# A change to a kernel

A Trainium2 kernel in Tile. Each change is traced through the code before it is run; then its result is given, and at the end why.

## The inputs

From the reference program:

~~~python
D_MODEL = 1024
BATCH = 1
SEQ = 512
DEPTH = 2
DEC_BATCH = 8
DEC_SEQ = 4
PAST_LEN = 1024
PAGE_SIZE = 128
N_HEADS_RET = 4
HD_RET = 128
D_RET = N_HEADS_RET * HD_RET
N_HEADS_ATT = 8
HD_ATT = 64
D_ATT = N_HEADS_ATT * HD_ATT
D_MIX = D_RET + D_ATT
D_IN = 4 * D_RET + 3 * D_ATT
SPLITS = (D_RET, 2 * D_RET, 3 * D_RET, 4 * D_RET, 4 * D_RET + D_ATT, 4 * D_RET + 2 * D_ATT)
DIL_PATTERNS = ((128, 1), (512, 4), (2048, 16))
WIN_MAX = 2048
RET_CHUNK = 128
D_FF = 2816
CONV_W = 3
ROPE_THETA = 10000.0
EPS = 1e-6
kernel_name = "hybrid_retention_dilated_attn_convffn_step"
_drawn_inputs = setup_inputs
def setup_inputs(seed: int = 0) -> dict:
    key = jax.random.key(seed)
    ks = jax.random.split(key, 20)
    f32 = jnp.float32
    nrm = lambda k, shape, scale: scale * jax.random.normal(k, shape, f32)
    w_ctx = min(WIN_MAX, PAST_LEN)
    return {
        "x_prompt": nrm(ks[0], (BATCH, SEQ, D_MODEL), 1.0),
        "x_sample": nrm(ks[1], (DEC_BATCH, DEC_SEQ, D_MODEL), 1.0),
        "cache_win_k": nrm(ks[2], (DEPTH, DEC_BATCH, w_ctx, N_HEADS_ATT, HD_ATT), 1.0),
        "cache_win_v": nrm(ks[3], (DEPTH, DEC_BATCH, w_ctx, N_HEADS_ATT, HD_ATT), 1.0),
        "state_ret": nrm(ks[4], (DEPTH, DEC_BATCH, N_HEADS_RET, HD_RET, HD_RET), 0.5),
        "state_conv": nrm(ks[5], (DEPTH, DEC_BATCH, CONV_W - 1, 2 * D_FF), 0.5),
        "norm1_w": 1.0 + nrm(ks[6], (DEPTH, D_MODEL), 0.02),
        "w_in": nrm(ks[7], (DEPTH, D_MODEL, D_IN), D_MODEL ** -0.5),
        "ret_gn_w": 1.0 + nrm(ks[8], (DEPTH, D_RET), 0.02),
        "w_out": nrm(ks[9], (DEPTH, D_MIX, D_MODEL), D_MIX ** -0.5),
        "norm2_w": 1.0 + nrm(ks[10], (DEPTH, D_MODEL), 0.02),
        "w_up": nrm(ks[11], (DEPTH, D_MODEL, 2 * D_FF), D_MODEL ** -0.5),
        "conv_w": nrm(ks[12], (DEPTH, CONV_W, 2 * D_FF), CONV_W ** -0.5),
        "conv_b": nrm(ks[13], (DEPTH, 2 * D_FF), 0.02),
        "w_down": nrm(ks[14], (DEPTH, D_FF, D_MODEL), D_FF ** -0.5),
        "final_norm_w": 1.0 + nrm(ks[15], (D_MODEL,), 0.02),
    }
def setup_inputs(seed=0):
    import zlib
    import numpy as np
    out = dict(_drawn_inputs(seed))
    spreads = {}
    factors = {'ret_gn_w': 4.656, 'final_norm_w': 8.177, 'conv_b': 4.267}
    for name, (base, spread) in spreads.items():
        noise = np.random.default_rng([zlib.crc32(name.encode()), seed]).standard_normal(out[name].shape)
        drawn = base * np.exp(spread * noise) if base else spread * noise
        out[name] = __import__('jax').numpy.asarray(drawn.astype(out[name].dtype))
    for name, factor in factors.items():
        out[name] = (out[name] * factor).astype(out[name].dtype)
    return out
~~~

## The kernel

This version passes the check below. Parts that the changes do not touch are left out, as marked.

~~~python
from contextlib import ExitStack
import numpy as np
import concourse.bass as bass
import concourse.tile as tile
from concourse import mybir
from concourse._compat import with_exitstack
F32 = mybir.dt.float32
F32R = mybir.dt.float32r
AF = mybir.ActivationFunctionType
OP = mybir.AluOpType
PSUM = bass.MemoryType.PSUM
DEPTH, D, SEQ, NB, T = 2, 1024, 512, 8, 4
PAST = 1024
NT = SEQ + NB * T
HC = NT // 2
PC = SEQ // 2
SC = NB * T // 2
KB = D // 128
ZB = 28
FB = 22
GROUPS = ((0, 5), (5, 10), (10, 14), (14, 18), (18, 22))
EPS = 1e-6
NEG = -1e30
BLK = 562
NBLK = 51
DECAY = [float(np.exp(np.float32(128.0) * np.log1p(-np.exp2(np.float32(-5.0 - h))))) for h in range(4)]
DECAY_S = [float(np.exp(np.float32(4.0) * np.log1p(-np.exp2(np.float32(-5.0 - h))))) for h in range(4)]
CONST = {}
_at = 0
for _n, _w in (("ident", 128), ("pbias", 512), ("sbias", 640), ("nbias", 64), ("dmask", 512), ("qdec", 512),
               ("kdec", 4), ("dmask_s", 128), ("kdec_s", 4), ("qdec_s", 16), ("own", 8)):
    CONST[_n] = (_at, _w)
    _at += _w
NCONST = _at
P_CONV, P_NORM, P_GN = 0, 352, 392
NPAR = 400
SEM = {"pe": 0.22, "act": 0.2, "dve": 0.14, "pool": 0.08, "sp": 0.1}
def need(kind, *aps, banks=0):
    return kind, aps, banks
def free_size(ap):
    n = 1
    for d in ap.shape[1:]:
        n *= d
    return n
class Clock:
    def __init__(self):
        self.now = dict.fromkeys(SEM, 0.0)
        self.dma = 0.0
        self.wrote, self.used = {}, {}
    @staticmethod
    def key(ap):
        return ap.tensor.name
    def when(self, eng, aps):
        t = 0.0
        for ap in aps:
            e, end = self.wrote.get(self.key(ap), (eng, 0.0))
            t = max(t, end if e == eng else end + SEM[eng])
        return t
    def issue(self, eng, outs, ins, cost):
        t = max(self.now[eng], self.when(eng, ins))
        for o in outs:
            for e, end in (self.wrote.get(self.key(o), (eng, 0.0)), self.used.get(self.key(o), (eng, 0.0))):
                if e != eng:
                    t = max(t, end + SEM[eng])
        end = t + cost
        self.now[eng] = end
        for i in ins:
            self.used[self.key(i)] = (eng, end)
        for o in outs:
            self.wrote[self.key(o)] = (eng, end)
class Engine:
    def __init__(self, clock, kind, eng):
        self.clock, self.kind, self.eng = clock, kind, eng
    def __getattr__(self, method):
        f = getattr(self.eng, method)
        def call(*args, **kw):
            aps = [a for a in args if isinstance(a, bass.AP)]
            named = {k: a for k, a in kw.items() if isinstance(a, bass.AP)}
            outs, ins = aps[:1], aps[1:] + [a for k, a in named.items() if k != "accum_out"]
            if "accum_out" in named:
                outs.append(named["accum_out"])
            if method == "tensor_tensor_reduce":
                outs.append(ins.pop())
            self.charge(method, outs, ins, args, kw)
            return f(*args, **kw)
# ... lines 86 to 112 left out
PACE = 0.4
URGENT = ("evac", "norm", "tail", "ffn", "feed")
class Stream:
    def __init__(self, clock, share):
        self.clock = clock
        self.credit = 0.0
        self.share = share
        self.gens = []
        self.banks = 4
        self.block = 0
    def spawn(self, gen, name, first=None):
        g = [gen, name, first or need("if", lambda: True)]
        if name == "norm":
            self.gens.insert(0, g)
        else:
            self.gens.append(g)
    def _run(self, g):
        t = self.clock.now["pe"]
        try:
            g[2] = next(g[0])
        except StopIteration:
            self.gens.remove(g)
        self.credit -= self.clock.now["pe"] - t
    def _ready(self, g, now):
        kind, aps, banks = g[2]
        if kind == "if":
            return aps[0]()
        if banks > self.banks:
            return False
        if kind == "pe":
            return self.clock.when(kind, aps) <= now
        idle = g[1] in URGENT or self.clock.now[kind] <= now + 0.6
        return idle and self.clock.when(kind, aps) <= now + 0.25
    def one(self, gated):
# ... lines 147 to 157 left out
        return piece is not None
    def pump(self, cost=0.0):
        self.credit = min(self.credit + self.share * cost, 4.0)
        while self.one(True):
            pass
    def before(self, aps):
        while self.clock.when("pe", aps) > self.clock.now["pe"] and self.one(False):
            pass
    def until(self, cond):
        while not cond():
            if not self.one(False):
                wait = [g for g in self.gens if g[2][0] != "if" and g[2][2] <= self.banks]
                self._run(min(wait, key=lambda g: self.clock.when(g[2][0], g[2][1])))
    def drain(self, name):
        self.until(lambda: not any(g[1].startswith(name) for g in self.gens))
@with_exitstack
def trunk(ctx: ExitStack, tc: tile.TileContext, xin, w_in, w_out, w_up, w_down, kc, vc, s0, sctx_d, params_d,
# ... lines 175 to 177 left out
    pe, act, dve, pool, sp = (Engine(clock, k, e) for k, e in (
        ("pe", nc.tensor), ("act", nc.scalar), ("dve", nc.vector), ("pool", nc.gpsimd), ("sp", nc.sync)))
    cpool = ctx.enter_context(tc.tile_pool(name="consts", bufs=1))
    wpool = ctx.enter_context(tc.tile_pool(name="weights", bufs=1))
    work = ctx.enter_context(tc.tile_pool(name="work", bufs=1))
    psum = ctx.enter_context(tc.tile_pool(name="psum", bufs=1, space=PSUM))
    ctx.enter_context(tc.manual_schedule())
    st = Stream(clock, 0.8)
    uid = [0]
    def name(s):
        uid[0] += 1
        return f"{s}_{uid[0]}"
    def blk(shape, dt=F32, s="b"):
        return work.tile(shape, dt, name=name(s), tag="blk", bufs=NBLK)
    def PE(*aps, banks=0):
        return need("pe", *aps, banks=banks)
    def EW(eng, *aps):
        return need(eng, *aps)
    def IF(f):
        return need("if", f)
    def store(dst, src):
        def gen():
            sp.dma_start(dst, src)
            return
            yield
        st.spawn(gen(), "store", EW("sp", src))
    rot = {}
    def rotate(t, tag, bufs):
        ends = rot.setdefault(tag, [])
        if len(ends) >= bufs:
            old = clock.key(ends[len(ends) - bufs])
            last = max(clock.used.get(old, ("pe", 0.0)), clock.wrote.get(old, ("pe", 0.0)), key=lambda v: v[1])
            clock.used[clock.key(t)] = last
        ends.append(t)
        return t
    def sec(shape):
        st.banks -= 1
        return psum.tile(shape, F32, name=name("sec"), tag="sec", bufs=4)
    def done(n=1):
        st.banks += n
    def small(shape, s, bufs):
        return work.tile(shape, F32, name=name(s), tag=s, bufs=bufs)
    main = []
    halves = []
    def add_block(src, nk, rhs, evac, pre=None):
        i = len(main)
        parts = [(0, nk)] if nk <= 4 else [(0, (nk + 1) // 2), ((nk + 1) // 2, nk)]
        main.append(dict(src=src, nk=nk, rhs=rhs, evac=evac, pre=pre, first=len(halves), parts=parts))
        for a, b in parts:
            halves.append((i, a, b))
    raw, split = {}, {}
    def load_w(s):
        if s < len(halves):
            i, a, b = halves[s]
            raw[s] = rotate(wpool.tile([128, b - a, 128], F32, name=name("raw"), tag="raw", bufs=6), "raw", 6)
            sp.dma_start(raw[s], main[i]["src"][:, a:b, :])
    def split_w(s):
        if s < len(halves):
            i, a, b = halves[s]
            if i >= len(main) - KB:
                hi, lo = (blk([128, b - a, 128], F32R, n) for n in ("wh", "wl"))
            else:
                hi, lo = (rotate(wpool.tile([128, b - a, 128], F32R, name=name(n), tag=n, bufs=5), n, 5)
                          for n in ("wh", "wl"))
            w = raw.pop(s)
            act.activation(hi, w, AF.Copy)
            dve.tensor_sub(lo, w, hi.bitcast(F32))
            split[s] = (hi, lo)
    x = [cpool.tile([128, 2, HC], F32, name=f"x{n}") for n in range(KB)]
    par = cpool.tile([128, NPAR], F32, name="par")
    ones = cpool.tile([128, 128], F32, name="ones")
    eps = cpool.tile([128, 1], F32, name="eps")
    cst = cpool.tile([128, NCONST], F32, name="cst")
    C = {n: cst[:, a:a + w] for n, (a, w) in CONST.items()}
    ident = C["ident"]
    def load_consts():
        sp.dma_start(cst, consts_d)
    evacs = []
    def main_bank():
        st.until(lambda: len(evacs) < 2)
        return rotate(psum.tile([128, 2, 512], F32, name=name("ps"), tag="main", bufs=2), "main", 2)
    class Norm:
        def __init__(self, idx):
            self.idx = idx
            self.h, self.l = [], []
            self.acc = self.rstd = None
        def weight(self, n):
            return par[:, P_NORM + self.idx * 8 + n:P_NORM + self.idx * 8 + n + 1]
        def feed(self, n):
            if n == 0:
                act.preload_act_table_set("natural_log_exp_and_others")
            sq = blk([128, 2, HC], F32, "sq")
            if n == KB - 1:
                act.activation(sq, x[n], AF.Square)
            w = self.weight(n)
            h = blk([128, 2, HC], F32R, "xh")
            l = blk([128, 2, HC], F32R, "xl")
            act.activation(h, x[n], AF.Copy, scale=w)
            dve.scalar_tensor_tensor(l, x[n], w, h.bitcast(F32), op0=OP.mult, op1=OP.subtract)
            self.h.append(h)
            self.l.append(l)
            if n < KB - 1:
                act.activation(sq, x[n], AF.Square)
            self.add(n, sq)
        def later(self, n):
            def gen():
                self.feed(n)
                return
                yield
            st.spawn(gen(), "feed", EW("act", x[n]))
        def ready(self, n=KB):
            st.until(lambda: len(self.h) >= n)
        def add(self, n, sq):
            if n == 0:
                self.acc = sq
            else:
                (dve if n == KB - 1 else pool).tensor_add(self.acc, self.acc, sq)
        def rsqrt(self, c, ps, r, v, t):
            act.activation(r[:, c], ps[:, :HC], AF.Ln, bias=eps, scale=1.0 / D)
            act.activation(r[:, c], r[:, c], AF.Exp, scale=-0.5)
            dve.tensor_scalar(v[:, c], ps[:, :HC], -0.5 / D, -0.5 * EPS, op0=OP.mult, op1=OP.add)
            yield EW("dve", r)
            dve.tensor_mul(t[:, c], r[:, c], r[:, c])
            yield EW("dve", t)
            dve.tensor_mul(t[:, c], t[:, c], v[:, c])
            yield EW("dve", t)
            dve.scalar_tensor_tensor(r[:, c], t[:, c], 1.5, r[:, c], op0=OP.add, op1=OP.mult)
        def finish(self):
            yield IF(lambda: len(self.h) == KB)
            yield PE(self.acc, banks=2)
            ps = [sec([128, 512]) for c in range(2)]
            for c in range(2):
                pe.matmul(ps[c][:, :HC], lhsT=ones, rhs=self.acc[:, c, :], start=True, stop=True)
            self.acc = None
            r, v, t = (blk([128, 2, HC], F32, s) for s in ("rstd", "var", "tmp"))
            for c in range(2):
                yield EW("act", ps[c])
                yield from self.rsqrt(c, ps[c], r, v, t)
                done()
            self.rstd = r
    class Last(Norm):
        def part(self, n, c, ps):
            if n == 0:
                if c == 0:
                    act.preload_act_table_set("natural_log_exp_and_others")
                self.parts, self.out, self.sq = 0, [], {}
            if n % 2 == 0:
                self.out.append(blk([128, 2, HC], F32, "yo"))
            xc, o = x[n][:, c], self.out[-1]
            dve.tensor_add(xc, xc, ps)
            st.spawn(self.square(n, c, xc, o), "feed", EW("act", xc))
            if n == KB - 1:
                st.spawn(self.tail(c, self.out), "tail")
        def square(self, n, c, xc, o):
            sq = blk([128, HC], F32, "sq")
            act.activation(sq, xc, AF.Square)
            act.activation(o[:, n % 2], xc, AF.Copy, scale=self.weight(n))
            if n == 0:
                self.acc = sq
            elif n < KB - 2:
                (dve if c else pool).tensor_add(self.acc, self.acc, sq)
            else:
                self.sq[n] = sq
            self.parts += 1
            return
            yield
        def tail(self, c, out):
            yield IF(lambda: self.parts >= KB - 2)
            yield PE(self.acc, banks=1)
            p = sec([128, 512])
            pe.matmul(p[:, :HC], lhsT=ones, rhs=self.acc, start=True, stop=False)
            for n in (KB - 2, KB - 1):
                yield IF(lambda: n in self.sq)
                yield PE(self.sq[n])
                pe.matmul(p[:, :HC], lhsT=ones, rhs=self.sq[n], start=False, stop=n == KB - 1)
            yield EW("act", p)
            r, v, t = (blk([128, 1, HC], F32, s) for s in ("rstd", "var", "tmp"))
            yield from self.rsqrt(0, p, r, v, t)
            done()
            for m in (0, 2, 1, 3):
                yield EW("dve", r)
                (pool if m == 1 or c == 0 else dve).tensor_mul(out[m], out[m], r.to_broadcast([128, 2, HC]))
                sp.dma_start(y_o[c, :, 2 * m:2 * m + 2], out[m])
    norms = [[Norm(0), Norm(2)], [Norm(1), Norm(3)], [Last(4)]]
    def rhs_of(norm):
        def get(k):
            norm.ready(k + 1)
            return norm.h[k], norm.l[k]
        return get
    def two(ap, w):
        return ap.rearrange("p (c n) -> p c n", c=2)
    def scaled_out(ps, rstd, dst):
        dve.tensor_mul(two(dst[:, 0:SEQ], PC), ps[:, :, 0:PC], rstd[:, :, 0:PC])
        dve.tensor_mul(two(dst[:, SEQ:NT], SC), ps[:, :, PC:HC], rstd[:, :, PC:HC])
    def rotary_out(ps, cos, sin, half, dst):
        a = blk([128, 2, HC], F32, "ra")
        b = blk([128, 2, HC], F32, "rb")
        dve.tensor_mul(a, ps[:, :, :HC], cos)
        for q in range(0, 128, 2 * half):
            lo, hi = slice(q, q + half), slice(q + half, q + 2 * half)
            dve.tensor_mul(b[lo], ps[hi, :, :HC], sin[hi])
            dve.tensor_mul(b[hi], ps[lo, :, :HC], sin[lo])
        pool.tensor_add(two(dst[:, 0:SEQ], PC), a[:, :, 0:PC], b[:, :, 0:PC])
        pool.tensor_add(two(dst[:, SEQ:NT], SC), a[:, :, PC:HC], b[:, :, PC:HC])
    def rsqrt_small(out, var, n):
        v = small([128, n], "rsv", 2)
        t = small([128, n], "rst", 2)
        act.activation(out, var, AF.Ln, bias=eps)
        act.activation(out, out, AF.Exp, scale=-0.5)
        dve.tensor_scalar(v, var, -0.5, -0.5 * EPS, op0=OP.mult, op1=OP.add)
        yield EW("dve", out)
        dve.tensor_mul(t, out, out)
        dve.tensor_mul(t, t, v)
        dve.scalar_tensor_tensor(out, t, 1.5, out, op0=OP.add, op1=OP.mult)
    def lazy(evac, norm):
        def start(ps):
            def gen():
                yield IF(lambda: norm.rstd is not None)
                yield EW("dve", ps, norm.rstd)
                evac(ps)
                evacs.pop(0)
            evacs.append(ps)
            st.spawn(gen(), "evac")
        return start
    class Layer:
        pass
    def rope_tables(L, l, first):
        def load():
            tabs = []
            for j in (first, first + 1):
                t = blk([128, 2, HC], F32, "rope")
                sp.dma_start(t, rope_d[:, j])
                tabs.append(t)
            L.tab[first] = tabs
        return load
    def fold_tables(L, first, norm):
        for t in L.tab[first]:
            pool.tensor_mul(t, t, norm.rstd)
    def att_pair(L, l, hp):
        q, k, v = L.qa[hp], L.ka[hp], L.va[hp]
        yield PE(v, banks=2)
        ps = sec([128, 4, 128])
# ... lines 420 to 425 left out
        vt = blk([128, 4, 128], F32, "vt")
        act.activation(vt, ps, AF.Copy)
        act.activation(L.vs[:, hp * 128:(hp + 1) * 128], ps2, AF.Copy)
        done(2)
        qs, ks = [], []
        kl = blk([128, SEQ], F32R, "kl")
        for s in range(2):
            r, o = slice(64 * s, 64 * s + 64), slice(64 - 64 * s, 128 - 64 * s)
            kk, qq = blk([128, SEQ], F32R, "kk"), blk([128, SEQ], F32R, "qq")
            yield EW("act", q, k)
            act.activation(qq[r], q[r, :SEQ], AF.Copy)
            act.activation(kk[r], k[r, :SEQ], AF.Copy)
            act.activation(kk[o], k[r, :SEQ], AF.Copy)
            yield EW("dve", qq, kk)
            dve.tensor_sub(qq[o], q[r, :SEQ], qq[r].bitcast(F32))
            dve.tensor_sub(kl[r], k[r, :SEQ], kk[r].bitcast(F32))
            qs.append(qq)
            ks.append(kk)
        del q, k
        L.qa[hp] = L.ka[hp] = None
        for i in range(4):
            yield from att_unit(L, hp, i, qs, ks, kl, vt)
    def att_unit(L, hp, i, qs, ks, kl, vt):
        n = (i + 1) * 128
        ps, pr, ms, pts = [], [], [], []
# ... lines 451 to 495 left out
    def pace(L):
        at = L.base + L.steps * PACE
        L.steps += 1
        return IF(lambda: st.block >= at)
# ... lines 500 to 534 left out
        yield PE(p, banks=2)
        ps = sec([128, 4, 128])
# ... lines 537 to 570 left out
        act.activation(o, po, AF.Copy, scale=m[:, 5:6])
        done()
        yield PE(o, banks=1)
        ps = sec([128, 4, 128])
# ... lines 575 to 582 left out
    def load_k(L, l, g, hp):
        L.kt[g, hp] = []
        for i in range(5):
            t = blk([128, 512], F32, "kt")
            sp.dma_start(t, kc[l, g, hp, i])
            L.kt[g, hp].append(t)
    def load_v(L, l, g, j):
        L.vt[g, j] = []
        for i in range(4):
            t = blk([128, 512], F32, "vt")
            sp.dma_start(t, vc[l, g, j, i])
            L.vt[g, j].append(t)
    def split_cat(L, k):
        h = blk([128, 2, HC], F32R, "ch")
        lo = blk([128, 2, HC], F32R, "cl")
        act.activation(h, L.cat[k], AF.Copy)
        dve.tensor_sub(lo, L.cat[k], h.bitcast(F32))
        L.cath[k] = (h, lo)
        L.cat[k] = None
# ... lines 602 to 609 left out
        yield PE(k, banks=1)
        ps = sec([128, 4, 128])
# ... lines 612 to 615 left out
        act.activation(kd, ps, AF.Copy, scale=C["kdec"][:, h:h + 1])
        done()
        yield PE(v, banks=1)
        ps = sec([128, 4, 128])
# ... lines 620 to 625 left out
        yield PE(k, q, banks=1)
        ps = sec([128, 4, 128])
# ... lines 628 to 634 left out
        yield PE(k, v, q, banks=1)
        ps = sec([32, 4, 128])
# ... lines 637 to 655 left out
        yield PE(kd, vt, banks=1)
        ps = sec([128, 4, 128])
# ... lines 658 to 666 left out
        yield PE(sm, qd, ss, banks=1)
# ... lines 668 to 673 left out
        on = blk([128, 4, 128], F32, "on")
# ... lines 675 to 689 left out
    def ret_gate(L, l, h, on):
        yield PE(on, banks=1)
        ps = sec([128, 4, 128])
        for c in range(4):
            pe.transpose(ps[:, c, :], on[:, c, :], ident)
        yield EW("dve", ps, L.sg[h])
        gw = par[:, P_GN + l * 4 + h:P_GN + l * 4 + h + 1]
        dve.scalar_tensor_tensor(L.cat[h][:, :, 0:PC], ps.rearrange("p (c a) n -> p c (a n)", c=2), gw,
                                 L.sg[h][:, :, 0:PC], op0=OP.mult, op1=OP.mult)
        done()
        L.have.add(("gate", h))
# ... lines 701 to 718 left out
        on = small([128, 128], "so", 1)
# ... lines 720 to 722 left out
        yield PE(on, banks=1)
        ps = sec([128, 128])
# ... lines 725 to 732 left out
    def ret_state(L, l):
        units = [(h, g) for h in range(4) for g in range(2)]
        bds = []
        for i in range(len(units) + 2):
            if i < len(units):
                h, g = units[i]
                bd = work.tile([96, 4, 128], F32R, name=name("bd"), tag="bd", bufs=3)
# ... lines 740 to 754 left out
    def mixer(l):
        L = Layer()
        norm = norms[l][0]
# ... lines 758 to 764 left out
        def begin():
            st.spawn(norm.finish(), "norm")
            rope_tables(L, l, 2)()
            L.qpad = work.tile([128, 4, NB, 32], F32, name=name("qpad"), tag="qpad", bufs=1)
# ... lines 769 to 772 left out
            def pairs(which):
                for hp in which:
                    yield IF(lambda: ("qa", hp) in L.have)
                    yield from att_pair(L, l, hp)
                L.have.add(("pairs", which))
# ... lines 778 to 791 left out
            def heads():
                for h in range(4):
                    yield IF(lambda: ("qr", h) in L.have)
                    yield from ret_head(L, l, h)
                yield IF(lambda: "ret_sample" in L.have)
                for h in range(4):
                    yield IF(lambda: ("gate", h) in L.have)
                    yield EW("act", L.cat[h])
                    split_cat(L, h)
# ... lines 801 to 804 left out
        def start_ret():
            L.qdp = work.tile([128, 4, NB, 32], F32, name=name("qdp"), tag="qpad2", bufs=1)
            pool.memset(L.qdp, 0.0)
            L.k3 = work.tile([96, 4, 128], F32R, name=name("k3"), tag="k3", bufs=1)
            L.v3 = work.tile([96, 4, 128], F32R, name=name("v3"), tag="v3", bufs=1)
            L.vss = small([32, 4, 128], "vss", 1)
            L.sts = small([32, 4, 32], "sts", 1)
        def va(hp):
            def evac(ps):
                if hp == 0:
                    fold_tables(L, 2, norm)
                L.va[hp] = blk([128, NT], F32, "va")
                scaled_out(ps, norm.rstd, L.va[hp])
                store(kv_o[l, 1, hp], L.va[hp])
            return evac
        def ka(hp):
            def evac(ps):
                L.ka[hp] = blk([128, NT], F32, "ka")
                rotary_out(ps, *L.tab[2], 32, L.ka[hp])
                pool.tensor_copy(L.ks[:, hp, :], L.ka[hp][:, SEQ:])
                store(kv_o[l, 0, hp], L.ka[hp])
            return evac
        def qa(hp):
            def evac(ps):
                L.qa[hp] = blk([128, NT], F32, "qa")
                rotary_out(ps, *L.tab[2], 32, L.qa[hp])
                for s in range(2):
                    r = slice(64 * s, 64 * s + 64)
                    c = (2 * hp + s) * T
                    pool.tensor_copy(L.qpad[r, hp, :, c:c + T],
                                     L.qa[hp][r, SEQ:].rearrange("p (b t) -> p b t", b=NB))
                L.cat[4 + hp] = blk([128, 2, HC], F32, "cat")
                L.have.add(("qa", hp))
                if hp == 2:
                    start_ret()
                if hp == 3:
                    L.tab.pop(2)
                    rope_tables(L, l, 0)()
                    fold_tables(L, 0, norm)
            return evac
        def g(h):
            def evac(ps):
                L.sg[h] = blk([128, 2, HC], F32, "sg")
                dve.tensor_mul(L.sg[h], ps[:, :, :HC], norm.rstd)
                if h == 3:
                    for i in range(4):
                        act.activation(L.sg[i], L.sg[i], AF.Silu)
                    act.preload_act_table_set("natural_log_exp_and_others")
                    L.have.add("sg")
            return evac
        def vr(h):
            def evac(ps):
                L.vr[h] = blk([128, NT], F32, "vr")
                scaled_out(ps, norm.rstd, L.vr[h])
            return evac
        def kr(h):
            def evac(ps):
                L.kr[h] = blk([128, NT], F32, "kr")
                rotary_out(ps, *L.tab[0], 64, L.kr[h])
            return evac
        def qr(h):
            def evac(ps):
                L.qr[h] = blk([128, NT], F32, "qr")
                rotary_out(ps, *L.tab[0], 64, L.qr[h])
                L.cat[h] = blk([128, 2, HC], F32, "catr")
                L.have.add(("qr", h))
                if h == 3:
                    L.tab.pop(0)
            return evac
        rhs = rhs_of(norm)
        order = []
        for hp in range(4):
            order += [(24 + hp, va(hp)), (20 + hp, ka(hp)), (16 + hp, qa(hp))]
        for h in range(4):
            order += [(8 + h, vr(h)), (4 + h, kr(h)), (h, qr(h))]
        for h in range(4):
            order.append((12 + h, g(h)))
        for n, (zb, evac) in enumerate(order):
            add_block(w_in[l, zb], KB, rhs, lazy(evac, norm), pre=begin if n == 0 else None)
        def pre_att():
            norm.h, norm.l = [], []
            st.drain(f"att{l}")
            for h in range(4):
                L.s0[h] = []
                for g in range(2):
                    t = blk([128, 4, 128], F32, "s0")
                    sp.dma_start(t, s0[l, h, :, g * 4:g * 4 + 4, :])
                    L.s0[h].append(t)
            L.have.add("s0")
            st.spawn(ret_state(L, l), f"rt{l}", IF(lambda: "ret" in L.have))
        def pre_ret():
            for k in range(4, 8):
                L.cath[k] = None
            st.drain(f"ret{l}")
            L.have.add("ret")
        n2 = norms[l][1]
        def add_att(n):
            return lambda ps: dve.tensor_add(x[n], x[n], ps[:, :, :HC])
        def add_ret(n):
            def evac(ps):
                dve.tensor_add(x[n], x[n], ps[:, :, :HC])
                n2.later(n)
            return evac
        for n in range(KB):
            add_block(w_out[l, n, :, 4:8, :], 4, lambda k: L.cath[4 + k], add_att(n),
                      pre=pre_att if n == 0 else None)
        for n in range(KB):
            add_block(w_out[l, n, :, 0:4, :], 4, lambda k: L.cath[k], add_ret(n), pre=pre_ret if n == 0 else None)
    def ffn(l):
        norm, nxt = norms[l][1], norms[l + 1][0]
        F = Layer()
        F.y, F.g = {}, {}
        rhs = rhs_of(norm)
        def begin():
            st.spawn(norm.finish(), "norm")
            F.ctx, F.last = [], []
            for s in range(2):
                t = blk([128, FB, NB, 2], F32, "ctx")
                sp.dma_start(t, sctx_d[l, :, s * FB:(s + 1) * FB])
                F.ctx.append(t)
                F.last.append(blk([128, FB, 18], F32, "last"))
        def conv(ps, s, j):
            yield IF(lambda: norm.rstd is not None)
            yield EW("dve", ps, norm.rstd)
            blkno = s * FB + j
            u = blk([128, BLK], F32, "u")
            us = u[:, 514:562].rearrange("p (b j) -> p b j", j=6)
            pool.memset(u[:, 0:2], 0.0)
            pool.tensor_copy(us[:, :, 0:2], F.ctx[s][:, j])
            dve.tensor_mul(two(u[:, 2:514], PC), ps[:, :, 0:PC], norm.rstd[:, :, 0:PC])
            dve.tensor_mul(u[:, 514:562].rearrange("p (c b j) -> p c b j", c=2, j=6)[:, :, :, 2:6],
                           ps[:, :, PC:HC].rearrange("p c (b t) -> p c b t", t=T),
                           norm.rstd[:, :, PC:HC].rearrange("p c (b t) -> p c b t", t=T))
            w = [par[:, P_CONV + (l * 44 + blkno) * 4 + j:P_CONV + (l * 44 + blkno) * 4 + j + 1] for j in range(4)]
            c = blk([128, BLK - 2], F32, "c")
            act.activation(c, u[:, 2:562], AF.Identity, bias=w[3], scale=w[2])
            pool.tensor_copy(F.last[s][:, j, 0:2], u[:, 512:514])
            pool.tensor_copy(F.last[s][:, j, 2:18].rearrange("p (b j) -> p b j", j=2), us[:, :, 4:6])
            evacs.pop(0)
            yield EW("dve", c)
            dve.scalar_tensor_tensor(c, u[:, 1:561], w[1], c, op0=OP.mult, op1=OP.add)
            dve.scalar_tensor_tensor(c, u[:, 0:560], w[0], c, op0=OP.mult, op1=OP.add)
            yield EW("act", c)
            if s == 0:
                act.activation(c, c, AF.Silu)
                F.g[j] = c
                return
            yield IF(lambda: j in F.g)
            g = F.g.pop(j)
            yield EW("pool", c, g)
            y = blk([128, 2, HC], F32, "y")
            pool.tensor_mul(y[:, :, 0:PC], two(g[:, 0:512], PC), two(c[:, 0:512], PC))
            tail = lambda t: t[:, 512:560].rearrange("p (c b j) -> p c b j", c=2, j=6)[:, :, :, 2:6]
            pool.tensor_mul(y[:, :, PC:HC].rearrange("p c (b t) -> p c b t", t=T), tail(g), tail(c))
            yield EW("act", y)
            h = blk([128, 2, HC], F32R, "yh")
            act.activation(h, y, AF.Copy)
            yield EW("dve", h)
            lo = blk([128, 2, HC], F32R, "yl")
# ... lines 964 to 969 left out
        def up(s, j):
            def evac(ps):
                evacs.append(ps)
                st.spawn(conv(ps, s, j), "ffn")
            return evac
        def down(n, last):
            def evac(ps):
                dve.tensor_add(x[n], x[n], ps[:, :, :HC])
                if last:
                    nxt.later(n)
            return evac
        def add_up(gi):
            for j in range(*GROUPS[gi]):
                add_block(w_up[l, j], KB, rhs, up(0, j), pre=begin if j == 0 else None)
                add_block(w_up[l, FB + j], KB, rhs, up(1, j))
        def add_down(gi):
            a, b = GROUPS[gi]
            last = gi == len(GROUPS) - 1
            def free():
                st.drain("ffn" if last else "none")
                for j in range(*GROUPS[gi - 1]):
                    F.y.pop(j)
            for n in range(KB):
                add_block(w_down[l, n, :, a:b, :], b - a, lambda k, a=a: F.y[a + k], down(n, last),
                          pre=free if n == 0 and gi else None)
        add_up(0)
        for gi in range(1, len(GROUPS)):
            add_up(gi)
            add_down(gi - 1)
        add_down(len(GROUPS) - 1)
    for l in range(DEPTH):
        mixer(l)
        ffn(l)
    sp.dma_start(par, params_d)
    dve.memset(ones, 1.0)
    dve.memset(eps, EPS)
    sp.dma_start(x[0], xin[:, 0])
    sp.dma_start(x[1], xin[:, 1])
    load_w(0)
    for n in range(2, KB):
        sp.dma_start(x[n], xin[:, n])
    for s in range(1, 6):
        load_w(s)
    load_consts()
    norms[0][0].feed(0)
    split_w(0)
    for n in range(1, 4):
        norms[0][0].feed(n)
    split_w(1)
    for n in range(4, KB):
        norms[0][0].feed(n)
    split_w(2)
    passes = ((0, 0), (0, 1), (1, 0))
    for i, b in enumerate(main[:-KB]):
        st.block = i
        if b["pre"]:
            b["pre"]()
        nk = b["nk"]
        ps = main_bank()
        parts = []
        for pi, (a, e) in enumerate(b["parts"]):
            s = b["first"] + pi
            parts.append((s, range(a, e)))
        for s, ks in parts:
            load_w(s + 6)
            split_w(s + 3)
            w = split.pop(s)
            for k in ks:
                r = b["rhs"](k)
                st.before([*w, *r])
                for j, (wi, ri) in enumerate(passes):
                    for c in range(2):
                        pe.matmul(ps[:, c, :HC], lhsT=w[wi][:, k - ks[0], :], rhs=r[ri][:, c, :],
                                  start=k == 0 and j == 0, stop=k == nk - 1 and j == 2)
                st.pump(0.7)
        b["evac"](ps)
        st.pump()
    main[-KB]["pre"]()
    for c in range(2):
        for n, b in enumerate(main[-KB:]):
            s, nk = b["first"], b["nk"]
            if c == 0:
                load_w(s + 6)
                split_w(s + 3)
            ps = main_bank()
            w = split[s]
            for k in range(nk):
                r = b["rhs"](k)
                st.before([*w, *r])
                for j, (wi, ri) in enumerate(passes):
                    pe.matmul(ps[:, 0, :HC], lhsT=w[wi][:, k, :], rhs=r[ri][:, c, :],
                              start=k == 0 and j == 0, stop=k == nk - 1 and j == 2)
                st.pump(0.35)
            norms[DEPTH][0].part(n, c, ps[:, 0, :HC])
            st.pump()
    st.drain("")
def _tables():
    f = np.float32
    lg = np.log1p(-np.exp2(f(-5.0) - np.arange(4, dtype=f))).astype(f)
    out = np.zeros((128, NCONST), f)
    def put(n, a):
        o, w = CONST[n]
        out[:a.shape[0], o:o + w] = a.reshape(a.shape[0], w)
    put("ident", np.eye(128, dtype=f))
    i, j = np.arange(128)[:, None], np.arange(128)[None, :]
    def bias(count):
        c = np.maximum(count, 1).astype(np.float64)
        return np.where(count > 0, 8.0 * np.log(c), NEG).astype(f)
    d = i - j
    four, sixteen = (d % 4 == 0).astype(int), (d % 16 == 0).astype(int)
    far = four + sixteen
    put("pbias", np.concatenate([bias(far), bias(far), bias((d <= 0) + far), bias((d >= 0) * (1 + far))], axis=1))
    t = np.arange(128)[:, None] % 4
    old = np.arange(128)
    pos = np.concatenate([512 + np.arange(512), (old // 4) * 16 + old % 4])[None, :]
    dist = PAST + t - pos
    count = (dist <= 128).astype(int) + ((dist % 4 == 0) & (dist <= 512)) + ((dist % 16 == 0) & (dist <= 2048))
    put("sbias", bias(count))
    nb = np.zeros((128, 2, NB * T), int)
    for g in range(2):
        for q in range(128):
            for tt in range(q % T + 1):
                nb[q, g, (4 * g + q // 32) * T + tt] = 1 + 2 * (tt == q % T)
    put("nbias", bias(nb))
    scale = f(128 ** -0.5)
    diff = (j - i).astype(f)
    dm = np.stack([np.where(diff >= 0, np.exp(np.maximum(diff, 0) * lg[h]), 0) * scale for h in range(4)], axis=1)
    put("dmask", dm.astype(f))
    put("qdec", np.broadcast_to(np.exp((np.arange(128, dtype=f) + 1)[None, None, :] * lg[None, :, None]),
                                (128, 4, 128)).astype(f))
    put("kdec", (np.exp((f(127) - np.arange(128, dtype=f))[:, None] * lg[None, :]) * scale).astype(f))
    a = np.arange(32)
    same = (a[:, None] // T) == (a[None, :] // T)
    ds = (a[None, :] - a[:, None]).astype(f)
    put("dmask_s", np.stack([np.where(same & (ds >= 0), np.exp(np.maximum(ds, 0) * lg[h]), 0) * scale
                             for h in range(4)], axis=1).astype(f))
    put("kdec_s", (np.exp((f(T - 1) - (a % T).astype(f))[:, None] * lg[None, :]) * scale).astype(f))
    put("qdec_s", np.broadcast_to(np.exp((np.arange(T, dtype=f) + 1)[None, None, :] * lg[None, :, None]),
                                  (128, 4, T)).astype(f))
    put("own", np.concatenate([a[:, None] // T == np.arange(NB)[None, :]] * 3).astype(f))
    rope = np.zeros((128, 4, 2, HC), f)
    p = np.arange(NT)
    p = np.where(p < SEQ, p, PAST + (p - SEQ) % T).astype(f)
    for first, half in ((0, 64), (2, 32)):
        e = (-np.arange(half, dtype=f) / f(half)).astype(f)
        inv = np.power(10000.0, e.astype(np.float64)).astype(f)
        ang = (p[None, :] * inv[:, None]).astype(f).astype(np.float64)
        cos, sin = _chunk(np.cos(ang).astype(f)), _chunk(np.sin(ang).astype(f))
        rope[:, first] = np.concatenate([cos] * (128 // half))
        rope[:, first + 1] = np.concatenate([sin, -sin] * (64 // half))
    return out, rope
def _chunk(a):
    p = a[..., :SEQ].reshape(a.shape[:-1] + (2, PC))
    s = a[..., SEQ:].reshape(a.shape[:-1] + (2, SC))
    return np.concatenate([p, s], axis=-1)
def _layout(i):
    g = {k: np.asarray(v) for k, v in i.items()}
    a = {}
    tok = np.concatenate([g["x_prompt"].reshape(SEQ, D), g["x_sample"].reshape(NB * T, D)])
    a["xin"] = _chunk(tok.T.reshape(KB, 128, NT).transpose(1, 0, 2))
    def w(n):
        m = g[n]
        return m.reshape(DEPTH, m.shape[1] // 128, 128, m.shape[2] // 128, 128).transpose(0, 3, 2, 1, 4)
    for n in ("w_in", "w_out", "w_up", "w_down"):
        a[n] = w(n)
    old = np.arange(128)
    old = (old // 4) * 16 + old % 4
    k, v = g["cache_win_k"], g["cache_win_v"]
    k = k.reshape(DEPTH, 2, 4, PAST, 4, 128).transpose(0, 1, 4, 2, 5, 3)
    ko = k[..., old].transpose(0, 1, 2, 4, 3, 5).reshape(DEPTH, 2, 4, 1, 128, 512)
    a["kc"] = np.concatenate([k[..., 512:], ko], axis=3)
    v = v.reshape(DEPTH, 2, 4, PAST, 512)
    vn = v[:, :, :, 512:].reshape(DEPTH, 2, 4, 4, 128, 512).transpose(0, 1, 3, 2, 4, 5)
    a["vc"] = np.concatenate([vn, v[:, :, None, :, old]], axis=2)
    a["s0"] = g["state_ret"].transpose(0, 2, 3, 1, 4)
    a["sctx"] = g["state_conv"].reshape(DEPTH, NB, 2, 2 * FB, 128).transpose(0, 4, 3, 1, 2)
    cw = np.concatenate([g["conv_w"], g["conv_b"][:, None]], axis=1).reshape(DEPTH, 4, 2 * FB, 128)
    norm = np.concatenate([g["norm1_w"], g["norm2_w"], g["final_norm_w"][None]]).reshape(5, KB, 128)
    gn = g["ret_gn_w"].reshape(DEPTH, 4, 128)
    a["params"] = np.concatenate([cw.transpose(3, 0, 2, 1).reshape(128, -1), norm.transpose(2, 0, 1).reshape(128, -1),
                                  gn.transpose(2, 0, 1).reshape(128, -1)], axis=1)
    a["consts"], a["rope"] = _tables()
    return {n: np.ascontiguousarray(v, dtype=np.float32) for n, v in a.items()}
_INS = ["xin", "w_in", "w_out", "w_up", "w_down", "kc", "vc", "s0", "sctx", "params", "consts", "rope"]
_OUTS = {"y_o": (2, 128, KB, HC), "kv_o": (DEPTH, 2, 4, 128, NT), "pret_o": (DEPTH, 4, 128, 128),
         "sret_o": (DEPTH, 4, 128, NB, 128), "conv_o": (DEPTH, 128, 2 * FB, 18)}
def kernel(**inputs):
    import concourse.bacc as bacc
    from concourse.bass_utils import run_bass_kernel_spmd as run
    arrays = _layout(inputs)
    nc = bacc.Bacc("TRN2", target_bir_lowering=False, num_devices=1)
    args = [nc.dram_tensor(n, arrays[n].shape, F32, kind="ExternalInput").ap() for n in _INS]
    args += [nc.dram_tensor(n, s, F32, kind="ExternalOutput").ap() for n, s in _OUTS.items()]
    with tile.TileContext(nc) as tc:
        trunk(tc, *args)
    r = run(nc, [{n: arrays[n] for n in _INS}], core_ids=[0]).results[0]
    y, kv, pret, sret, conv = (np.asarray(r[n]) for n in _OUTS)
    y = y.transpose(1, 2, 0, 3)
    y = np.concatenate([y[..., :PC].reshape(128, KB, SEQ), y[..., PC:].reshape(128, KB, NB * T)], axis=-1)
    y = y.transpose(2, 1, 0).reshape(NT, D)
    kv = kv.transpose(0, 1, 4, 2, 3).reshape(DEPTH, 2, NT, 8, 64)
    kvp, kvs = kv[:, :, :SEQ], kv[:, :, SEQ:].reshape(DEPTH, 2, NB, T, 8, 64)
    conv = conv.transpose(0, 3, 2, 1).reshape(DEPTH, 18, 2 * FB * 128)
    return (y[:SEQ].reshape(1, SEQ, D), y[SEQ:].reshape(NB, T, D), kvp[:, 0][:, None], kvp[:, 1][:, None],
            pret[:, None], conv[:, None, :2], kvs[:, 0], kvs[:, 1], sret.transpose(0, 3, 1, 2, 4),
            conv[:, 2:].reshape(DEPTH, NB, 2, 2 * FB * 128))
~~~

## The check

Each version is built for the chip and then run in the instruction-level simulator with its race detector on. The run must end, and the outputs must be finite and agree with the reference within bounds. A version can fail by a data race, a semaphore race, a deadlock, NaN or inf, wrong values, a read of memory that it has not written, or a refusal by the build. The simulator fills memory that was never written with NaN and refuses most reads of bytes that still belong to an earlier tile. Tile gives a tile its slot at its first write; tiles of one tag take their slots in the order in which the code first writes them, while other ready work may be reordered; a deadlock over slots is found when the kernel is built.

## Change 1, to the kernel above

~~~diff
--- before.py
+++ after.py
@@ -32,8 +32,10 @@
     CONST[_n] = (_at, _w)
     _at += _w
 NCONST = _at
-P_CONV, P_NORM, P_GN = 0, 352, 392
-NPAR = 400
+P_NORM, P_GN = 0, 40
+NPAR = 48
+NCONV = 352
+EARLY = 640
 SEM = {"pe": 0.22, "act": 0.2, "dve": 0.14, "pool": 0.08, "sp": 0.1}
 def need(kind, *aps, banks=0):
     return kind, aps, banks
@@ -245,13 +247,12 @@
             split[s] = (hi, lo)
     x = [cpool.tile([128, 2, HC], F32, name=f"x{n}") for n in range(KB)]
     par = cpool.tile([128, NPAR], F32, name="par")
+    taps = cpool.tile([128, NCONV], F32, name="taps")
     ones = cpool.tile([128, 128], F32, name="ones")
     eps = cpool.tile([128, 1], F32, name="eps")
-    cst = cpool.tile([128, NCONST], F32, name="cst")
-    C = {n: cst[:, a:a + w] for n, (a, w) in CONST.items()}
+    cst = [cpool.tile([128, n], F32, name=f"cst{n}") for n in (EARLY, NCONST - EARLY)]
+    C = {n: cst[0][:, a:a + w] if a < EARLY else cst[1][:, a - EARLY:a - EARLY + w] for n, (a, w) in CONST.items()}
     ident = C["ident"]
-    def load_consts():
-        sp.dma_start(cst, consts_d)
     evacs = []
     def main_bank():
         st.until(lambda: len(evacs) < 2)
@@ -263,12 +264,7 @@
             self.acc = self.rstd = None
         def weight(self, n):
             return par[:, P_NORM + self.idx * 8 + n:P_NORM + self.idx * 8 + n + 1]
-        def feed(self, n):
-            if n == 0:
-                act.preload_act_table_set("natural_log_exp_and_others")
-            sq = blk([128, 2, HC], F32, "sq")
-            if n == KB - 1:
-                act.activation(sq, x[n], AF.Square)
+        def scale(self, n):
             w = self.weight(n)
             h = blk([128, 2, HC], F32R, "xh")
             l = blk([128, 2, HC], F32R, "xl")
@@ -276,9 +272,27 @@
             dve.scalar_tensor_tensor(l, x[n], w, h.bitcast(F32), op0=OP.mult, op1=OP.subtract)
             self.h.append(h)
             self.l.append(l)
-            if n < KB - 1:
+        def feed(self, n):
+            if n == 0:
+                act.preload_act_table_set("natural_log_exp_and_others")
+            sq = blk([128, 2, HC], F32, "sq")
+            if n == KB - 1:
+                act.activation(sq, x[n], AF.Square)
+                self.scale(n)
+            else:
+                self.scale(n)
                 act.activation(sq, x[n], AF.Square)
             self.add(n, sq)
+        def square(self, n):
+            sq = blk([128, 2, HC], F32, "sq")
+            if n < 4:
+                pool.tensor_mul(sq, x[n], x[n])
+            else:
+                act.activation(sq, x[n], AF.Square)
+            if n == 0:
+                self.acc = sq
+            else:
+                (pool if n < 4 else dve).tensor_add(self.acc, self.acc, sq)
         def later(self, n):
             def gen():
                 self.feed(n)
@@ -389,9 +403,19 @@
         dve.tensor_mul(t, out, out)
         dve.tensor_mul(t, t, v)
         dve.scalar_tensor_tensor(out, t, 1.5, out, op0=OP.add, op1=OP.mult)
-    def lazy(evac, norm):
+    def lazy(evac, norm, copy=False):
         def start(ps):
-            def gen():
+            def gen(ps=ps):
+                if copy:
+                    raw_ps = blk([128, 2, HC], F32, "ev")
+                    yield EW("act", ps)
+                    act.activation(raw_ps, ps[:, :, :HC], AF.Copy)
+                    ps = raw_ps
+                    evacs.pop(0)
+                    yield IF(lambda: norm.rstd is not None)
+                    yield EW("dve", ps, norm.rstd)
+                    evac(ps)
+                    return
                 yield IF(lambda: norm.rstd is not None)
                 yield EW("dve", ps, norm.rstd)
                 evac(ps)
@@ -880,7 +904,7 @@
         for h in range(4):
             order.append((12 + h, g(h)))
         for n, (zb, evac) in enumerate(order):
-            add_block(w_in[l, zb], KB, rhs, lazy(evac, norm), pre=begin if n == 0 else None)
+            add_block(w_in[l, zb], KB, rhs, lazy(evac, norm, l == 0 and n == 0), pre=begin if n == 0 else None)
         def pre_att():
             norm.h, norm.l = [], []
             st.drain(f"att{l}")
@@ -935,7 +959,7 @@
             dve.tensor_mul(u[:, 514:562].rearrange("p (c b j) -> p c b j", c=2, j=6)[:, :, :, 2:6],
                            ps[:, :, PC:HC].rearrange("p c (b t) -> p c b t", t=T),
                            norm.rstd[:, :, PC:HC].rearrange("p c (b t) -> p c b t", t=T))
-            w = [par[:, P_CONV + (l * 44 + blkno) * 4 + j:P_CONV + (l * 44 + blkno) * 4 + j + 1] for j in range(4)]
+            w = [taps[:, (l * 44 + blkno) * 4 + j:(l * 44 + blkno) * 4 + j + 1] for j in range(4)]
             c = blk([128, BLK - 2], F32, "c")
             act.activation(c, u[:, 2:562], AF.Identity, bias=w[3], scale=w[2])
             pool.tensor_copy(F.last[s][:, j, 0:2], u[:, 512:514])
@@ -1000,47 +1024,73 @@
     for l in range(DEPTH):
         mixer(l)
         ffn(l)
-    sp.dma_start(par, params_d)
+    first = norms[0][0]
+    act.preload_act_table_set("natural_log_exp_and_others")
     dve.memset(ones, 1.0)
     dve.memset(eps, EPS)
-    sp.dma_start(x[0], xin[:, 0])
-    sp.dma_start(x[1], xin[:, 1])
-    load_w(0)
-    for n in range(2, KB):
-        sp.dma_start(x[n], xin[:, n])
-    for s in range(1, 6):
-        load_w(s)
-    load_consts()
-    norms[0][0].feed(0)
-    split_w(0)
-    for n in range(1, 4):
-        norms[0][0].feed(n)
-    split_w(1)
+    sp.dma_start(par, params_d[:, :NPAR])
+    start = (("x", 0), ("w", 0), ("x", 1), ("w", 2), ("x", 2), ("x", 3), ("w", 1), ("x", 4), ("w", 3), ("x", 5),
+             ("x", 6), ("x", 7))
+    for what, n in start:
+        if what == "x":
+            sp.dma_start(x[n], xin[:, n])
+        else:
+            load_w(n)
+    load_w(4)
+    load_w(5)
+    for what, n in start:
+        if what == "x":
+            first.scale(n)
+            if n < 4:
+                first.square(n)
+        else:
+            split_w(n)
     for n in range(4, KB):
-        norms[0][0].feed(n)
-    split_w(2)
+        first.square(n)
     passes = ((0, 0), (0, 1), (1, 0))
-    for i, b in enumerate(main[:-KB]):
-        st.block = i
+    def products(b, ps, k, w, k0):
+        r = b["rhs"](k)
+        st.before([*w, *r])
+        for j, (wi, ri) in enumerate(passes):
+            for c in range(2):
+                pe.matmul(ps[:, c, :HC], lhsT=w[wi][:, k - k0, :], rhs=r[ri][:, c, :],
+                          start=k == 0 and j == 0, stop=k == b["nk"] - 1 and j == 2)
+    main[0]["pre"]()
+    sp.dma_start(cst[0], consts_d[:, :EARLY])
+    ps = [main_bank() for _ in range(2)]
+    for k in range(KB):
+        if k == KB // 2:
+            load_w(6)
+            load_w(7)
+            split_w(4)
+        for n in range(2):
+            s = 2 * n + k // 4
+            products(main[n], ps[n], k, split[s], k // 4 * 4)
+            if k % 4 == 3:
+                split.pop(s)
+            st.pump(0.7)
+    load_w(8)
+    load_w(9)
+    split_w(5)
+    split_w(6)
+    sp.dma_start(cst[1], consts_d[:, EARLY:])
+    sp.dma_start(taps, params_d[:, NPAR:])
+    for n in range(2):
+        main[n]["evac"](ps[n])
+    del ps
+    st.pump()
+    for i, b in enumerate(main[2:-KB]):
+        st.block = i + 2
         if b["pre"]:
             b["pre"]()
-        nk = b["nk"]
         ps = main_bank()
-        parts = []
         for pi, (a, e) in enumerate(b["parts"]):
             s = b["first"] + pi
-            parts.append((s, range(a, e)))
-        for s, ks in parts:
             load_w(s + 6)
             split_w(s + 3)
             w = split.pop(s)
-            for k in ks:
-                r = b["rhs"](k)
-                st.before([*w, *r])
-                for j, (wi, ri) in enumerate(passes):
-                    for c in range(2):
-                        pe.matmul(ps[:, c, :HC], lhsT=w[wi][:, k - ks[0], :], rhs=r[ri][:, c, :],
-                                  start=k == 0 and j == 0, stop=k == nk - 1 and j == 2)
+            for k in range(a, e):
+                products(b, ps, k, w, a)
                 st.pump(0.7)
         b["evac"](ps)
         st.pump()
@@ -1146,8 +1196,8 @@
     cw = np.concatenate([g["conv_w"], g["conv_b"][:, None]], axis=1).reshape(DEPTH, 4, 2 * FB, 128)
     norm = np.concatenate([g["norm1_w"], g["norm2_w"], g["final_norm_w"][None]]).reshape(5, KB, 128)
     gn = g["ret_gn_w"].reshape(DEPTH, 4, 128)
-    a["params"] = np.concatenate([cw.transpose(3, 0, 2, 1).reshape(128, -1), norm.transpose(2, 0, 1).reshape(128, -1),
-                                  gn.transpose(2, 0, 1).reshape(128, -1)], axis=1)
+    a["params"] = np.concatenate([norm.transpose(2, 0, 1).reshape(128, -1), gn.transpose(2, 0, 1).reshape(128, -1),
+                                  cw.transpose(3, 0, 2, 1).reshape(128, -1)], axis=1)
     a["consts"], a["rope"] = _tables()
     return {n: np.ascontiguousarray(v, dtype=np.float32) for n, v in a.items()}
 _INS = ["xin", "w_in", "w_out", "w_up", "w_down", "kc", "vc", "s0", "sctx", "params", "consts", "rope"]
~~~

### Trace

1. The diff in order:
   - `P_NORM, P_GN = 0, 40`, `NPAR = 48`, `NCONV = 352`, `EARLY = 640`: a new parameter layout.
   - `taps` is split from `par`; `cst` becomes two tiles; `load_consts` goes.
   - `Norm.feed` is cut into `scale` plus the square; a new `square` uses Pool for n < 4; blk tag.
   - `lazy` gains `copy`: PSUM is copied to a blk tile "ev" and `evacs` is popped early. It is on only for layer 0, block 0 (`va(0)`).
   - `conv` reads `taps`.
   - The start is rewritten: load order, splits, blocks 0 and 1 interleaved on the two main tiles, constants DMAed in pieces, main loop from block 2.
   - `_layout` reorders `params`.

2. Constants. Offsets are ident 0, pbias 128, sbias 640, nbias 1280, dmask 1344. With EARLY = 640, ident and pbias fall in `cst[0]`, pbias ending exactly at 640; the rest use `a - EARLY` in `cst[1]`. NCONST is 2528, so widths are 640 and 1888, matching the slices `consts_d[:, :EARLY]` and `[:, EARLY:]`. No entry straddles.

3. Parameters. The host now concatenates 40 norm, 8 gn, 352 taps. `par` takes columns 0 to 47 and `taps` takes 48 to 399. The first tap index is 0; the last is (44 + 43)*4 + 3 = 351. The gn index reaches 40 + 4 + 3 = 47. The column counts agree, and total SBUF is 400 columns as before.

4. Is any constant read before its DMA is issued? `cst[0]` is issued after `main[0]["pre"]()` and before the first pump. `cst[1]` and `taps` are issued after the 16 products, though pumps run between. Pieces shown waiting behind `begin` are gated: `pairs` on `("qa", hp)`, `heads` on `("qr", h)`. Those flags come only from evacuations, spawned after both DMAs. Part of `begin` and the sample code is left out. `finish` reads only `ones`, `eps` and `acc`. `conv` runs much later. On the printed lines every reader follows its writer.

5. Weight slots, raw (6). Allocation order is 0, 2, 1, 3, 4, 5. Before the products, splits 0, 2, 1, 3 are emitted, so at k = 4 `load_w(6)` and `load_w(7)` reuse the slots of 0 and 2, already read. `load_w(8)` and `load_w(9)` reuse 1 and 3. In the loop, block 2 has first = 4: `load_w(10)` reuses the slot of 4, split at k = 4. Nothing is skipped or repeated.

6. Weight slots, wh/wl (5). Splits 0, 2, 1, 3, then 4 fill five. Splits 5 and 6 need the slots of 0 and 2, whose matmuls ended at k = 3 in code order. At s = 4, `split_w(7)` takes the slot of 1, last used at k = 7. `split.pop(4)` finds the entry made at k = 4. No first write waits on a later reader.

7. Products. s = 2*n + k//4 gives halves 0, 1 for block 0 and 2, 3 for block 1; the weight index is k minus 0 or 4. `start` is at k = 0, j = 0 and `stop` at k = 7, j = 2, per c. Each main tile `[128, 2, 512]` is two banks, so the four open groups sit in four banks; the Trainium skill says a first matmul clears the bits of its own bank only. Interleaving blocks 0 and 1 therefore does not clear a partial sum.

8. Norm sum. n = 0 writes `acc` through `pool.tensor_mul`; n = 1 to 3 add on Pool; n = 4 to 7 add on Vector. All operands are SBUF fp32, legal for Pool, and each Q7 core reads only its own partitions. `acc` is set before `finish` is spawned, and the eight `h` exist then, so its `IF` holds. `Last.square` overrides the new method with another signature, but only `norms[0][0]` calls the new one. The activation table is preloaded before the first activation.

9. The copied block. The activation reads `ps[:, :, :HC]`, writes `raw_ps` `[128, 2, 272]`, then pops `evacs`. `scaled_out` indexes up to HC, which fits. `evacs` serves as a counter, so popping the head is harmless. Block 2 gets a main tile once the count is 1, with the copy already emitted, so its matmul can wait on that read.

10. Can `ka(0)` overtake `va(0)`? This matters: `va(0)` runs `fold_tables(L, 2, norm)`, and `ka(0)` reads `L.tab[2]`. Both wait for `norm.rstd`, but block 0 now also waits for `raw_ps`. If rstd were traced before the products ended, block 1 would be ready at once while `raw_ps` was still being copied, and would use unfolded tables.

11. Estimate of that timing. x7 is the twelfth large transfer, around 11 µs by DMA rate. Scalar then does scale(7) and squares 4 to 7, about 0.6 µs each, and Vector adds: `acc` near 15 µs. The products are 16 times about 0.7 µs from about 5 µs, ending near 16 µs, plus the norm matmuls. `finish` then needs Ln, Exp and three Vector steps for c = 0, and only then for c = 1, so rstd is set several µs after the last product. Meanwhile the copy needs only ps0, and is issued on Scalar while `finish` waits for Vector. Then `raw_ps` ends before rstd, both generators are limited by the same rstd time, and generator 0 stands earlier in `gens`. The cost function and the body of `one` are left out, so this order is estimated rather than proved.

12. Blk slots. Early live tiles are 16 h/l, `acc` and squares, two rope tables, three norm tiles and one "ev"; "ev" is last read in `va(0)`, before attention fills the pool. Hidden loads prevent an exact total, but the extra tile is short-lived. `del ps` only drops names; later blocks rebind.

13. Weighing. The indices, slots, banks and constant loads agree. The riskiest new access is `rotary_out` in `ka(0)` reading tables that `va(0)` must fold first; the line keeping it in order is `yield IF(lambda: norm.rstd is not None)`, with rstd coming after the copy. The version is expected to pass; wrong values from that order are the main residual risk, then a slot deadlock.

Verdict before the run: it passes the check (chance of passing: 82 in 100).

### Result

The version passed the check.

## Why change 1 passed

A near version deadlocked:

~~~text
DeadlockException: Deadlock detected!
Tile cst_82 (needed by I-317, InstDMACopy from kernel.py::87) is waiting for a slot of tag 'cst' (without tag= or offset=, a tile's tag is its name) of pool 'consts' (bufs=1); all of that tag's slots are held by cst_81.
If the tiles on a line above must be live at the same time, raise bufs= for their tag or give some of them another tag.
  line 1210, in kernel: with tile.TileContext(nc) as tc:
~~~

From that version to this one:

~~~diff
--- before.py
+++ after.py
@@ -251,5 +251,5 @@
     ones = cpool.tile([128, 128], F32, name="ones")
     eps = cpool.tile([128, 1], F32, name="eps")
-    cst = [cpool.tile([128, n], F32, name="cst") for n in (EARLY, NCONST - EARLY)]
+    cst = [cpool.tile([128, n], F32, name=f"cst{n}") for n in (EARLY, NCONST - EARLY)]
     C = {n: cst[0][:, a:a + w] if a < EARLY else cst[1][:, a - EARLY:a - EARLY + w] for n, (a, w) in CONST.items()}
     ident = C["ident"]
@@ -1065,5 +1065,8 @@
             split_w(4)
         for n in range(2):
-            products(main[n], ps[n], k, split[2 * n + k // 4], k // 4 * 4)
+            s = 2 * n + k // 4
+            products(main[n], ps[n], k, split[s], k // 4 * 4)
+            if k % 4 == 3:
+                split.pop(s)
             st.pump(0.7)
     load_w(8)
~~~

The place most easily broken is the splitting of `cst`. The change turns one constants tile into two tiles that are both needed at the same time: `C` maps names with `a < EARLY` onto `cst[0]` and the rest onto `cst[1]`. `cpool` has `bufs=1`, and a tile without `tag=` or `offset=` takes its name as its tag, as the message states. So, with neither a `tag=` of their own nor a raised `bufs=`, both tiles need different names, and `name=f"cst{n}"` gives them: `n` is 640 for the first and 2528 - 640 = 1888 for the second, hence cst640 and cst1888, each with its own slot.

In the near version both were named "cst". The message says that `cst_82`, needed by the DMA I-317, waits for a slot of tag 'cst' while `cst_81` holds all of them. The first write of the second tile, likely `sp.dma_start(cst[1], consts_d[:, EARLY:])`, could not get a slot. The rule comes from the message. The build finds this, so no program results and nothing reaches a chip.

The other listed hunk drops weights with `split.pop(s)` after their last use. The near version kept them in `split`; the message does not name those tiles, and what that hunk alone would do is not run.

The trace in hindsight. The outcome was right, but no step closed the risk that the near run shows: step 2 checks offsets and widths of the two `cst` tiles and never their names or tags in a pool with `bufs=1`. Step 6 notes "`split.pop(4)` finds the entry" in the main loop and does not mention the new `split.pop(s)` of the interleaved products; no run shown isolates the effect of that line. Steps 10 and 11 spend their care on `ka(0)` overtaking `va(0)`; step 11 is an estimate resting on left-out `charge` and `one`, and says so. That order is fixed by `Clock` and `Stream` while the kernel is traced; the pass shows that the values came out right with it, and the order itself is not printed. Step 4 rests in part on left-out lines of `begin`. Recounted: 640 and 1888, 40 + 8 + 352 = 400, last tap 351, raw and wh/wl slots.

To carry over. When one tile in a `bufs=1` pool is split into several made in a comprehension and all stay live, check that each gets a name or tag of its own, or that `bufs=` for their shared tag is raised to hold them all, because the name is the default tag.
